# A change to a kernel

A Trainium2 kernel in raw Bass. Each change is traced through the code before it is run; then its result is given, and at the end why.

## The inputs

From the reference program:

~~~python
D_MODEL = 1024
BATCH = 1
SEQ = 512
DEPTH = 2
CHUNK = 64
N_EVEN = (DEPTH + 1) // 2
N_ODD = DEPTH // 2
EPS = 1e-6
POOL_WIDTH = D_MODEL // 2
POOL_WINDOWS = (2, 4, 8, 16)
POOL_N_GROUPS = len(POOL_WINDOWS)
POOL_GROUP = POOL_WIDTH // POOL_N_GROUPS
ATT_HEAD_DIM = 64
ATT_HEADS = (D_MODEL // 2) // ATT_HEAD_DIM
ATT_WIDTH = ATT_HEADS * ATT_HEAD_DIM
ATT_PREV_CHUNKS = 8
REL_CLIP = 256
MIX_IN = POOL_WIDTH + 3 * ATT_WIDTH
MIX_OUT = POOL_WIDTH + ATT_WIDTH
SSM_EXPAND = 2
SSM_D_INNER = SSM_EXPAND * D_MODEL
SSM_HEAD_DIM = 64
SSM_HEADS = SSM_D_INNER // SSM_HEAD_DIM
SSM_GROUPS = 8
SSM_HEADS_PER_GROUP = SSM_HEADS // SSM_GROUPS
SSM_D_STATE = 128
SSM_D_CONV = 4
SSM_CONV_DIM = SSM_D_INNER + 2 * SSM_GROUPS * SSM_D_STATE
SSM_IN = SSM_D_INNER + SSM_CONV_DIM + SSM_HEADS
DT_MIN = 0.001
DT_MAX = 0.1
MOE_GROUPS = 4
MOE_EXPERTS_PER_GROUP = 8
MOE_EXPERTS = MOE_GROUPS * MOE_EXPERTS_PER_GROUP
MOE_TOP_K = 2
MOE_D_FF = D_MODEL // 8
CTX_LEN = 256
GRID_W = 64
def setup_inputs(seed=0):
    out = dict(first_inputs(seed))
    for name, value in second_inputs(seed + 1).items():
        if name != "x":
            out[name + "_2"] = value
    return out
def setup_inputs(seed=0):
    import zlib
    import numpy as np
    out = dict(_drawn_inputs(seed))
    spreads = {}
    factors = {'rel_bias': 3.024,
     'ssm_conv_b': 3.513,
     'moe_b_group': 4.255,
     'moe_b_expert': 4.02,
     'cf_conv_b_2': 8.0,
     'cf_ln_b_2': 8.0,
     'att_sink_2': 8.0}
    for name, (base, spread) in spreads.items():
        noise = np.random.default_rng([zlib.crc32(name.encode()), seed]).standard_normal(out[name].shape)
        drawn = base * np.exp(spread * noise) if base else spread * noise
        out[name] = jnp.asarray(drawn.astype(out[name].dtype))
    for name, factor in factors.items():
        out[name] = (out[name] * factor).astype(out[name].dtype)
    return out
~~~

## The kernel

This version passes the check below. Parts that the changes do not touch are left out, as marked.

~~~python
from contextlib import ExitStack, contextmanager
import concourse.bass as bass
from concourse import mybir
F32 = mybir.dt.float32
ALU = mybir.AluOpType
ACT = mybir.ActivationFunctionType
AX = mybir.AxisListType.X
P = 128
S = 512
L = 256
D = 1024
KD = D // P
EPS = 1e-6
RING = 8
# ... lines 15 to 58 left out
class Count:
    def __init__(self, eng, key, sems, old, new):
        self.eng, self.key, self.sems, self.old, self.new = eng, key, sems, old, new
        self.n, self.local = {}, {}
        self.loop_name, self.i, self.last = None, None, None
    def landing(self, key, name):
        return self._bump(key, 16, name)
    def step(self, name=None):
        return self._bump(self.key, 1, name)
# ... lines 68 to 70 left out
        at = (key, self.loop_name, book[key])
# ... lines 72 to 77 left out
    def _value(self, at, lag=0):
# ... lines 79 to 85 left out
    def at(self, name, lag=0):
        return self._value(self.old[name], lag) if self.old else 1
    def own(self):
        return self._value(self.last)
    def doer(self, name):
        return self.sems(self.old[name][0] if self.old else self.key)
# ... lines 92 to 94 left out
        self.local, self.last = {}, None
# ... lines 96 to 102 left out
        self.last = (self.key, None, self.n.get(self.key, 0)) if self.n.get(self.key) else None
class Ring:
    def __init__(self, lane):
        self.lane, self.n, self.l, self.parts, self.cut = lane, 0, 0, [], None
    def next(self):
        if self.lane.loop_name is None:
            n = self.n
            self.n += 1
            if self.cut is None:
                return n % RING, ("use", n), self._flat(n - RING), 0
            slot = (n - self.cut) % RING2
            back = n - RING2 if n - RING2 >= self.cut else self.cut - 1 - (self.cut - 1 - slot) % RING
            return slot, ("use", n), self._flat(back), 0
        loop, l = self.lane.loop_name, self.l
        self.l += 1
        per = self.lane.old.get(("ring", loop), RING)
        back, lag = (l - RING, 0) if l >= RING else (l - RING + per, 1)
        return (self.n + l) % RING, ("use", loop, l), ("use", loop, back), lag
    def _flat(self, n):
        for start, per, count, loop in self.parts:
            if start <= n < start + per * count:
                return ("use", loop, (n - start) % per)
        return ("use", n) if n >= 0 else None
# ... lines 126 to 129 left out
    def leave(self, loop, count):
        self.lane.new[("ring", loop)] = self.l
# ... lines 132 to 134 left out
def program(nc, a, out, upto, old, new):
    ctx = ExitStack()
    with ctx:
# ... lines 138 to 147 left out
        ring = sb("ring", [P, RING, KD, P])
# ... lines 149 to 157 left out
        w_sum = ring[:, RING2:RING, :, :].rearrange("p a k n -> p (a k) n")
# ... lines 159 to 173 left out
        tensor_done, scalar_done, vector_done, gpsimd_done = (
            sems("tensor_done"), sems("scalar_done"), sems("vector_done"), sems("gpsimd_done"))
# ... lines 176 to 188 left out
        weights_landed = [sems(f"weights_{i}") for i in range(RING)]
# ... lines 190 to 203 left out
        for _n, _w in (("zero", 1), ("one", 1), ("warm", 1), ("eps", 1), ("eps2", 1), ("mod", 96), ("mod2", 96), ("A", 8), ("A2", 8),
# ... lines 205 to 225 left out
        def bank(name):
            return psum[:, old.get(("bank", name), 0), :]
# ... lines 228 to 300 left out
        held.append([ring[:, i].rearrange("p k n -> p (k n)") for i in (RING2, RING2 + 1)]
# ... lines 302 to 304 left out
        spare_tiles = [ring[:, 0:3].rearrange("p a k n -> p (a k n)"), ring[:, 3:6].rearrange("p a k n -> p (a k n)"),
# ... lines 306 to 309 left out
        CTX_FIRST = [("att_k", 0), ("att_v", 0), ("att_q", 0)]
        CTX_LAST = [("att_q", 1), ("att_q", 2), ("att_q", 3), ("cf_g", 0), ("cf_a", 0)]
# ... lines 312 to 378 left out
        pT_context = w_sum.rearrange("p m n -> p (m n)")[:, 2 * S:4 * S].rearrange("p (a b) -> p a b", b=S)
# ... lines 380 to 421 left out
        COL = dict(ret_q=0, ret_k=512, ret_v=1024, ret_z=1536, sc_b=2048, sc_c=2560, sc_x=3072, sc_z=3584, cf_a=4096,
                   cf_g=4608, cf_z=5120, att_q=5632, att_k=6144, att_v=6272, att_z=6400, gates=6912)
        KEYS = (("att_k", 0), ("att_v", 0))
        def first_pairs(l):
            cf = lambda c: (("cf_g", l, c), ("cf_a", l, c))
            q = lambda c: (("att_q", l, c), ("att_q", l, c + 1))
            return [cf(0), q(0), cf(1), q(2), cf(2), cf(3)]
# ... lines 429 to 441 left out
        def pairs(l):
            return first_pairs(l) + late_pairs(l)
        def after(a):
            some = first_pairs(a[1]) if a[0] in ("cf_g", "att_q") else late_pairs(a[1])
# ... lines 446 to 452 left out
        def before_sums(a):
            order = [p[0] for l in range(2) for p in pairs(l) if (p[0][0] == "by") == (a[0] == "by")]
            i = order.index(a)
            return order[i - 1] if i else None
        def depth(a):
            return 2 if a[0] == "by" else 4
        def sum_tile(a):
            return by_sum if a[0] == "by" else w_sum
        def blocks(a):
            if a[0] == "att_q" or a[0] in ("cf_g", "cf_a") and not ctx_here(*a):
# ... lines 463 to 468 left out
        def cu_parts(l, c, h):
            row = cu[c][:, 15:15 + S].rearrange("p (b h n) -> p h b n", h=2, n=P)[:, h]
            return [(row, 0, 2)] + ([(cu[c][:, 15 + CO + P * h:15 + CO + P * h + P].unsqueeze(1), 2, 3)] if ctx_here("cf_g", l, c) else [])
        def half4(t, h):
            return t.rearrange("p k n -> p (k n)").rearrange("p (j h n) -> p h j n", h=2, n=P)[:, h]
        def pair_dst(a):
            n, l, c = a[0], a[1], a[2]
            return {"ret_q": (rq, ("rq", l, c)), "ret_k": (rk, ("rk", l, c)), "ret_v": (rv, ("rv", l, c)),
                    "sc_c": (sc_in[:, 0, :], ("sc_cc", l, c)), "sc_x": (sc_in[:, 1, :], ("sc_xx", l, c)),
                    "sc_b": (sc_in[:, 0, :], ("sc_bb", l, c)), "att_q": (q_[:, c % 4, :], ("q_raw", l, c))}.get(n, (None, None))
# ... lines 479 to 494 left out
        def jobname(*x):
            return ("job",) + x
# ... lines 497 to 522 left out
        def _(eng):
            pe = Count(eng, "tensor_done", sems, old, new)
# ... lines 525 to 527 left out
            def job(*name):
                name = jobname(*name)
                if pe.loop_name is None:
# ... lines 531 to 537 left out
                    if b in held:
                        eng.wait_ge(pe.doer(("free",) + held[b]), pe.at(("free",) + held[b]))
                else:
# ... lines 541 to 543 left out
                    if b in st["in"]:
                        eng.wait_ge(pe.doer(("free",) + st["in"][b]), pe.at(("free",) + st["in"][b]))
                    else:
                        last = old.get(("lastjobs", pe.loop_name), {})
                        if b in last:
                            eng.wait_ge(pe.doer(("free",) + last[b]), pe.at(("free",) + last[b], lag=1))
# ... lines 550 to 553 left out
            def take(name=None):
                slot, use, _, _ = slots.next()
                if name is not None:
                    new[("slot", name)] = slot
                    new[("use", name)] = use
                eng.wait_ge(weights_landed[slot], pe.at(("landed",) + use))
                return ring[:, slot], ("freed",) + use
# ... lines 561 to 574 left out
            def pair(a, b, src, ready=None, between=None):
                nb = blocks(a)
                wa, used_a = take(a)
                wb, used_b = take(b)
# ... lines 579 to 585 left out
                low = lambda h: lambda k: flat(T3_first[:, k, :], nb) if h and a[0] in ("cf_g", "att_q") else halved(src[:, k, :], h, nb)
                high = lambda h: lambda k: halved(src[:, kd_ + k, :], h, nb)
                total = lambda j: lambda k: flat(T_[:, j, k, :], nb)
                s = lambda j: sum_tile(a)[:, kd_ * j:kd_ * j + kd_, :]
                x, x_full = job(*b, "0")
                if ready == "m":
                    for c in range(4):
                        eng.wait_ge(vector_done, pe.at(("mrg", a[1], c)))
# ... lines 594 to 600 stand in the diff
                        eng.wait_ge(vector_done, pe.at(("mrg", a[1], c)))
                w, w_full = job(*a, "0")
                product(w, wa[:, kd_:2 * kd_, :], high(0), True, ("P2", a))
# ... lines 604 to 626 stand in the diff
                    eng.wait_ge(vector_done, pe.at(("T4", ready, a[1])))
                product(x, wb[:, kd_:2 * kd_, :], total(2), False, [x_full, used_a, used_b])
            quads = {}
            def quad_part(q, kp):
                if kp == 0:
                    quads[q] = job("quad", q)
# ... lines 633 to 650 left out
            def norm_sum(name, src_n=KD, c=False, x=True):
# ... lines 652 to 661 left out
                for k in range(src_n):
# ... lines 663 to 672 left out
                    last = [("sq_used", name, k)]
                    if k == src_n - 1:
                        last.append(bc[1] if c else bx[1])
                    mm.then_inc(tensor_done, pe.step(last))
# ... lines 677 to 846 left out
            two = {}
# ... lines 848 to 855 left out
            def pair_head(g, n):
                a_, b_ = pair_jobs(g, n)
                wa, wb = take(("wa", g, n)), take(("wb", g, n))
                x = job(*b_[1:])
                half_product(x[0], wa[0][:, 0:4, :], low(0), True, ("Q1", g, n))
                w = job(*a_[1:])
                half_product(w[0], wa[0][:, 4:8, :], high(0), True, ("Q2", g, n))
                two[g, n] = wa, wb, x
            def pair_middle(g, n, beside=None):
                sums, st_ = pair_sum_tile(g, n), "A" if g == "A" else "ssm"
                wa, wb, x = two[g, n]
                z = job("ssm_z", g, n)
                eng.wait_ge(gpsimd_done, pe.at(("S1", "ssm", g, n)))
# ... lines 869 to 871 left out
                eng.wait_ge(gpsimd_done, pe.at(("S2", "ssm", g, n)))
                eng.wait_ge(vector_done, pe.at(("T2", st_)))
                half_product(x[0], sums[:, 4:8, :], total(g, 1), False, ("Q6", g, n))
                eng.wait_ge(scalar_done, pe.at(("copy_3", "ssm", g, n)))
                eng.wait_ge(gpsimd_done, pe.at(("S4", "ssm", g, n)))
                half_product(z[0], sums[:, 8:12, :], high(1), False, ("Q3", g, n))
                eng.wait_ge(scalar_done, pe.at(("copy_2", "ssm", g, n)))
                eng.wait_ge(gpsimd_done, pe.at(("S3", "ssm", g, n)))
                eng.wait_ge(vector_done, pe.at(("T3", st_)))
                half_product(x[0], wb[0][:, 0:4, :], low(1), False, ("Q7", g, n))
                if beside:
                    beside()
            def pair_tail(g, n):
                wa, wb, x = two[g, n]
                eng.wait_ge(vector_done, pe.at(("C22", "ssm", g, n)))
                eng.wait_ge(vector_done, pe.at(("T4", "A" if g == "A" else "ssm")))
                half_product(x[0], wb[0][:, 4:8, :], total(g, 2), False, [x[1], wa[1], wb[1]])
# ... lines 889 to 921 left out
            def scoresA(h):
                po, c = 64 * (h % 2), h // 2
                eng.wait_ge(scalar_done, pe.at(("qkA", c)))
                eng.wait_ge(scalar_done, pe.at(("qkA", 4 + c)))
                for t in range(4):
                    b, full = job("scA", h, t)
                    n = P * (t + 1)
                    nc.tensor.matmul(b[:, 0:n], qk[po:po + 64, c, t * P:(t + 1) * P],
                                            qk[po:po + 64, 4 + c, 0:n], start=True, stop=True).then_inc(tensor_done, pe.step(full))
# ... lines 931 to 936 left out
            for h in range(8):
# ... lines 938 to 950 left out
                po = 64 * (h % 2)
                for t in range(4):
                    mm = nc.tensor.matmul(b[po:po + 64, t * P:S], vTok[:, t, 64 * h:64 * h + 64],
# ... lines 954 to 1074 left out
            if stage_on(6):
                eng.wait_ge(small_landed, pe.at("small"))
                for l in range(2 if upto > 6 else 1):
# ... lines 1078 to 1105 left out
                    for n, q in KEYS:
                        linear((n, l, q), h_, c=l == 1, ready=("b2", l) if n == "att_k" else None)
# ... lines 1108 to 1110 left out
                    for i, (one, two) in enumerate(first_pairs(l)):
# ... lines 1112 to 1204 left out
                    def ret_kv(h):
                        eng.wait_ge(scalar_done, pe.at(("rk_tok", l, h)))
                        eng.wait_ge(gpsimd_done, pe.at(("rv_w", l, h)))
# ... lines 1208 to 1216 left out
                    def ret_out(h):
                        eng.wait_ge(scalar_done, pe.at(("rv_tok", l, h)))
                        eng.wait_ge(vector_done, pe.at(("rsc", l, h)))
                        eng.wait_ge(gpsimd_done, pe.at(("rq_w", l, h)))
# ... lines 1221 to 1289 left out
        def _(eng):
            sp = Count(eng, "sync_none", sems, old, new)
            slots = Ring(sp)
            outstanding = {}
            def put(src, dst=None):
                slot, use, before, lag = slots.next()
# ... lines 1296 to 1298 left out
                eng.dma_start(to, src).then_inc(weights_landed[slot], sp.landing(f"weights_{slot}", ("landed",) + use))
# ... lines 1300 to 1316 left out
            def expert_put(l, *some):
                for e in some:
# ... lines 1319 to 1322 left out
                            eng.wait_ge(tensor_done, sp.at(("full",) + (jobname("ssm", 7, "z1", "x") if l else jobname("cT", KD - 1))))
                    elif e == 2:
                        eng.wait_ge(tensor_done, sp.at(("full",) + jobname("out" + "AM"[l], 0, "x")))
                    elif e == 4:
                        eng.wait_ge(tensor_done, sp.at(("full",) + jobname("quad", QUAD_MOE[l])))
                    elif e == 5:
                        eng.wait_ge(tensor_done, sp.at(("full",) + jobname("h_tok", l, 3, 1)))
# ... lines 1330 to 1334 left out
                    elif e % HELD == 4:
                        eng.dma_start(ring[:, RING2:RING2 + 2].rearrange("p s k n -> p (s k n)"), w[:, 0:2 * D]).then_inc(expert_landed[4], sp.landing("expert_4", None))
# ... lines 1337 to 1417 left out
        def _(eng):
            ac = Count(eng, "scalar_done", sems, old, new)
# ... lines 1420 to 1429 left out
            def evac(job_, out_, n=S, rows=None, name=None):
                j = jobname(*job_)
                eng.wait_ge(ac.doer(("full",) + j), ac.at(("full",) + j))
# ... lines 1433 to 1437 left out
                eng.wait_ge(tensor_done, ac.at(("full",) + j))
                act(out_, bank(j)[:, 0:n], ACT.Tanh, scale=0.5).then_inc(scalar_done, ac.step(name))
            def squares(name, src, wait, n=KD, ctxs=None, first=0):
                for k in range(first, first + n):
                    wait(k)
                    prev = sq_state["hist"]
                    if len(prev) >= 2:
                        eng.wait_ge(ac.doer(("sq_used",) + prev[-2]), ac.at(("sq_used",) + prev[-2]))
                    if n == 1 and prev:
                        eng.wait_ge(ac.doer(("sq_used",) + prev[-1]), ac.at(("sq_used",) + prev[-1]))
# ... lines 1448 to 1452 left out
            def squares_of(kind, l, first):
                squares(("b2", 1) if kind == "b2" else "fin2", lambda k: xT[:, k, :],
                        lambda k: eng.wait_ge(vector_done, ac.at(("x_new", l + 1, k))), n=2, first=first,
# ... lines 1456 to 1465 left out
                    eng.wait_ge(tensor_done, ac.at(("full",) + j))
# ... lines 1467 to 1497 left out
                    eng.wait_ge(tensor_done, ac.at(("full",) + jobname("turn", QUAD_ORDER[QUAD_ORDER.index(q) - 1])))
# ... lines 1499 to 1534 left out
                eng.wait_ge(tensor_done, ac.at(("full",) + j))
# ... lines 1536 to 1546 left out
            for h in range(8):
                for t in range(4):
                    j = jobname("ptA", h, t)
                    eng.wait_ge(tensor_done, ac.at(("full",) + j))
                    if h >= 1:
                        eng.wait_ge(tensor_done, ac.at(("full",) + jobname("oA", h - 1)))
# ... lines 1553 to 1556 left out
                po = 64 * (h % 2)
                evac(("oA", h), aT[po:po + 64, 4 + h // 2, :], rows=(po, po + 64), name=("oA_c", h))
# ... lines 1559 to 1581 left out
                        eng.wait_ge(tensor_done, ac.at(("full",) + j))
# ... lines 1583 to 1601 left out
            if stage_on(3):
# ... lines 1603 to 1611 left out
                act(dtT[0:32, 1, :], dtT[0:32, 1, :], ACT.Ln, bias=col("one", rows=32)).then_inc(scalar_done, ac.step("dt_ln"))
# ... lines 1613 to 1627 left out
                def z_gate(g, zz):
# ... lines 1629 to 1631 left out
                    eng.wait_ge(ac.doer(("full",) + j), ac.at(("full",) + j))
# ... lines 1633 to 1648 left out
                        eng.wait_ge(tensor_done, ac.at(("full",) + j))
# ... lines 1650 to 1686 left out
                eng.wait_ge(tensor_done, ac.at(("full",) + j))
# ... lines 1688 to 1699 left out
                eng.wait_ge(tensor_done, ac.at(("full",) + j))
                act(rstd[:, 0:S], bank(j), ACT.Ln, bias=col("eps2"), scale=1.0 / D).then_inc(scalar_done, ac.step(("free",) + j))
                j = jobname("ss", "fin1", "x")
                eng.wait_ge(tensor_done, ac.at(("full",) + j))
# ... lines 1704 to 1707 left out
            if stage_on(6):
# ... lines 1709 to 1714 left out
                act(col("lgt", 0, 16), col("lgt", 0, 16), ACT.Ln, bias=col("one")).then_inc(scalar_done, ac.step("lgt"))
                zn = {"n": 0}
                def z_tanh_halves(z, order):
# ... lines 1718 to 1721 left out
                    for tag in order:
                        j = jobname(*z, tag)
                        eng.wait_ge(ac.doer(("full",) + j), ac.at(("full",) + j))
                        act(halved(zt(n), int(tag), nb), flat(bank(j), nb), ACT.Tanh, scale=0.5).then_inc(scalar_done, ac.step(("zt", n, tag)))
                def copies(a, b, beside=None):
                    w = blocks(a) * P
                    last = before(a)
                    x, z = bank(jobname(*b, "0")), bank(jobname(*a, "1"))
                    eng.wait_ge(tensor_done, ac.at(("P1", a)))
                    if last:
                        eng.wait_ge(vector_done, ac.at(("C22", last)))
# ... lines 1733 to 1735 left out
                    eng.wait_ge(tensor_done, ac.at(("P6", a)))
                    if last:
                        eng.wait_ge(vector_done, ac.at(("C12", last)))
                    copy(part_sum[:, 1, 0:w], x[:, 0:w]).then_inc(scalar_done, ac.step(("copy_2", a)))
                    eng.wait_ge(tensor_done, ac.at(("P5", a)))
# ... lines 1741 to 1746 left out
                    eng.wait_ge(tensor_done, ac.at(("full",) + j))
                    copy(halved(dst, 0, nb), flat(bank(j), nb)).then_inc(scalar_done, ac.step([("free",) + j, name + ("0",)]))
                for l in range(2 if upto > 6 else 1):
# ... lines 1750 to 1755 left out
                    for (n, q), to, name in zip(KEYS, (k_raw, v_raw), ("k_raw", "v_raw")):
# ... lines 1757 to 1762 left out
                    def cf_tanh(c):
                        eng.wait_ge(vector_done, ac.at(("cu_free", l, c)))
                        for h in range(2):
                            j = jobname("cf_g", l, c, "01"[h])
                            eng.wait_ge(ac.doer(("full",) + j), ac.at(("full",) + j))
# ... lines 1768 to 1777 left out
                    if cx:
                        eng.wait_ge(vector_done, ac.at(("cu_free", 0, 0)))
                        j = jobname("cf_g", 0, 0, "c")
                        eng.wait_ge(tensor_done, ac.at(("full",) + j))
                        act(cu[0][:, 15 + CO:15 + CO + L], bank(j)[:, 0:L], ACT.Tanh, scale=0.5).then_inc(scalar_done, ac.step([("free",) + j, ("cf_t", 0, 0, "c")]))
                    for i, (one, two) in enumerate(first_pairs(l)):
                        copies(one, two, beside=v_tok_out if i == 0 else None)
                        if one[0] == "cf_g":
                            cf_tanh(one[2])
                        else:
                            evac_half(two)
# ... lines 1789 to 1803 left out
                            eng.wait_ge(tensor_done, ac.at(("full",) + j))
# ... lines 1805 to 1811 left out
                        eng.wait_ge(tensor_done, ac.at(("full",) + jn))
# ... lines 1813 to 1822 left out
                            eng.wait_ge(tensor_done, ac.at(("full",) + jobname("av", l, rounds[r - 2][0])))
# ... lines 1824 to 1827 left out
                            eng.wait_ge(tensor_done, ac.at(("full",) + jn))
# ... lines 1829 to 1845 left out
                    def ret_decay(h):
# ... lines 1847 to 1850 left out
                        else:
                            eng.wait_ge(gpsimd_done, ac.at(("rq_w", l, h - 1)))
# ... lines 1853 to 1895 left out
                    for k in range(4):
                        eng.wait_ge(vector_done, ac.at(("cf_nd", l, k)))
                        if k == 0:
                            for pn, pk in sq_state["hist"]:
                                eng.wait_ge(ac.doer(("sq_used", pn, pk)), ac.at(("sq_used", pn, pk)))
# ... lines 1901 to 1919 left out
                    def gate_tanh(m, c, i, order):
# ... lines 1921 to 1925 left out
                        for tag in order:
                            j = jobname("gate", l, c, i, tag)
                            eng.wait_ge(ac.doer(("full",) + j), ac.at(("full",) + j))
# ... lines 1929 to 1949 left out
        def _(eng):
            ve = Count(eng, "vector_done", sems, old, new)
# ... lines 1952 to 1962 left out
            def full(*name):
                j = jobname(*name)
                eng.wait_ge(ve.doer(("full",) + j), ve.at(("full",) + j))
                return bank(j), ("free",) + j
            def landed(name):
                slot = old.get(("slot", name), 0)
                eng.wait_ge(weights_landed[slot], ve.at(("landed",) + old.get(("use", name), ("use", 0))))
                return ring[:, slot]
            def w_sums(a, b):
                wa, wb = landed(a), landed(b)
                last = before_sums(a)
                kd_, to = depth(a), sum_tile(a)
                if last:
                    eng.wait_ge(tensor_done, ve.at(("P5", last)))
                    eng.wait_ge(tensor_done, ve.at(("P6", last)))
                tt(to[:, 0:kd_, :], wb[:, 0:kd_, :], wb[:, kd_:2 * kd_, :], ALU.add).then_inc(vector_done, ve.step(("S1", a)))
                eng.wait_ge(vector_done, ve.own())
                tt(to[:, kd_:2 * kd_, :], to[:, 0:kd_, :], wa[:, 0:kd_, :], ALU.subtract).then_inc(vector_done, ve.step(("S2", a)))
                tt(wb[:, 0:kd_, :], wa[:, 0:kd_, :], wb[:, 0:kd_, :], ALU.subtract).then_inc(vector_done, ve.step(("S3", a)))
            def w_sum_4(a, b):
                slot = old.get(("slot", a), 0)
                last = before_sums(a)
                kd_, to = depth(a), sum_tile(a)
                if last:
                    eng.wait_ge(tensor_done, ve.at(("P3", last)))
                eng.wait_ge(vector_done, ve.at(("S2", a)))
                tt(to[:, 2 * kd_:3 * kd_, :], ring[:, slot, kd_:2 * kd_, :], to[:, kd_:2 * kd_, :], ALU.subtract).then_inc(vector_done, ve.step(("S4", a)))
            def combine(a, b, mid=None, late=None):
                nb = blocks(a)
                w = nb * P
                nxt = after(a)
                dst, name = pair_dst(a)
                ja0, ja1, jb0, jb1 = jobname(*a, "0"), jobname(*a, "1"), jobname(*b, "0"), jobname(*b, "1")
                eng.wait_ge(tensor_done, ve.at(("P2", a)))
                eng.wait_ge(scalar_done, ve.at(("copy_1", a)))
                if a[0] == "ret_q" and a[2]:
                    eng.wait_ge(gpsimd_done, ve.at(("rq_w", a[1], a[2] - 1)))
                to = flat(bank(ja0), nb) if dst is None else halved(dst, 0, nb)
                tt(to, flat(bank(ja0), nb), flat(part_sum[:, 0, :], nb), ALU.add).then_inc(vector_done, ve.step(
# ... lines 2002 to 2008 stand in the diff
                dst_b, name_b = pair_dst(b)
                to = flat(bank(jb1), nb) if dst_b is None else halved(dst_b, 1, nb)
                tt(to, flat(bank(jb0), nb), flat(part_sum[:, 0, :], nb), ALU.add).then_inc(vector_done, ve.step(
                    [("C22", a), ("full",) + jb1 if dst_b is None else name_b + ("1",)]))
                if late:
                    late()
                eng.wait_ge(tensor_done, ve.at(("P3", a)))
# ... lines 2016 to 2022 stand in the diff
                back = lambda x: x.rearrange("p (j r) -> p r j", r=4)
                if q < 6:
                    tt(back(col("mod", 16 * q, 16)), b[:, 0:16].rearrange("p (r j) -> p r j", j=4),
                       back(V("ada_b", 16 * q, 16)), ALU.add).then_inc(vector_done, ve.step([free, ("quad", q)]))
                    return
                bv = b[:, 0:32].rearrange("p (r v j) -> p r v j", v=2, j=4)
# ... lines 2029 to 2059 left out
            v.memset(col("one"), 1.0).then_inc(vector_done, ve.step())
# ... lines 2061 to 2071 left out
            eng.wait_ge(tensor_done, ve.at(("full",) + jobname("xT", KD - 1)))
# ... lines 2073 to 2078 left out
            def half_sums(to, st_):
                tt(to[:, 0], half(0, 1), half(0, 0), ALU.subtract).then_inc(vector_done, ve.step(("T1", st_)))
                eng.wait_ge(vector_done, ve.own())
                tt(to[:, 1], half(4, 1), to[:, 0], ALU.subtract).then_inc(vector_done, ve.step(("T2", st_)))
                eng.wait_ge(vector_done, ve.own())
                tt(to[:, 2], half(4, 0), to[:, 1], ALU.subtract).then_inc(vector_done, ve.step(("T4", st_)))
            def half_sum_3(st_):
                tt(half(0, 1), half(4, 1), half(0, 1), ALU.subtract).then_inc(vector_done, ve.step(("T3", st_)))
# ... lines 2087 to 2105 left out
            eng.wait_ge(tensor_done, ve.at(("full",) + jobname("inA", 1, "x")))
# ... lines 2107 to 2109 left out
            def pooling(g):
# ... lines 2111 to 2126 left out
                tt(other[:, 0:16], other[:, 16:32], src[:, 16:32], ALU.subtract).then_inc(vector_done, ve.step())
                stt(other[:, 32:16 + S], cur[:, 32:16 + S], 1.0 / WIN[g], src[:, 32:16 + S], ALU.mult, ALU.subtract).then_inc(vector_done, ve.step())
# ... lines 2129 to 2149 left out
                        eng.wait_ge(tensor_done, ve.at(("full",) + jobname("ptA", h - 2, t)))
# ... lines 2151 to 2188 left out
            def route(l):
# ... lines 2190 to 2200 left out
                tt(r1[:, :, 0:4], G, bc(m, 4), ALU.subtract).then_inc(vector_done, ve.step())
# ... lines 2202 to 2235 left out
                tt(rs_[:, 4, :], rs_[:, 3, :], rs_[:, 2, :], ALU.subtract).then_inc(vector_done, ve.step(("top2", l)))
# ... lines 2237 to 2258 left out
                tt(e_col[0:32, 3:4], e_col[0:32, 2:3], e_col[0:32, 1:2], ALU.subtract).then_inc(vector_done, ve.step())
# ... lines 2260 to 2277 left out
                tt(in_one[:, :, :], passed[:, :, 0:STEPS], passed[:, :, 1:STEPS + 1], ALU.subtract).then_inc(vector_done, ve.step())
# ... lines 2279 to 2357 left out
            if stage_on(3):
# ... lines 2359 to 2377 left out
                            eng.wait_ge(tensor_done, ve.at(("full",) + jobname("cb", g - 1, 3)))
# ... lines 2379 to 2412 left out
                def arg(h, t):
# ... lines 2414 to 2417 left out
                    ts(g_seg[:, h % 4, SOFF[t]:SOFF[t] + S - t * P], acs_b[:, h % 2, t * P:S],
                       dtTok[:, t, 32 + h:33 + h], 0.0, ALU.subtract, ALU.min).then_inc(vector_done, ve.step(("arg", h)))
# ... lines 2420 to 2468 left out
                        eng.wait_ge(tensor_done, ve.at(("full",) + jobname("ssm", 0, "z1", "x")))
# ... lines 2470 to 2558 left out
            if stage_on(6):
# ... lines 2560 to 2562 left out
                stt(col("lg", 0, 16), col("small", 0, 16), 0.0, col("lgt", 0, 16), ALU.min, ALU.subtract).then_inc(vector_done, ve.step())
# ... lines 2564 to 2581 left out
                for l in range(2 if upto > 6 else 1):
# ... lines 2583 to 2585 left out
                    if l:
                        modulated(("b2", l), V("norm_w_2", 8 * l, 8), M2(1, 0, 8), lambda k: M2(0, k), lambda k: xT[:, k, :],
                                  ctx_part=(M2(1, 0, 8, 1), lambda k: M2(0, k, 1, 1)))
                    lo0, lo1 = half4(hT[:, 0:4, :], 0), half4(hT[:, 0:4, :], 1)
                    hi0, hi1 = half4(hT[:, 4:8, :], 0), half4(hT[:, 4:8, :], 1)
                    rows_of = lambda j: T_sum[:, j].rearrange("p k (b n) -> p (k b) n", n=P)
                    eng.wait_ge(vector_done, ve.own())
# ... lines 2593 to 2602 stand in the diff
                            v.memset(cu[c][:, o:o + 15], 0.0).then_inc(vector_done, ve.step([("cu_free", l, c)]))
                    if cx:
                        x_between()
                    cw = lambda k, c: V(f"cf_conv_w_2{'ab'[l]}", 4 * k + c)
                    def glu(c):
                        for h in (1, 0):
                            eng.wait_ge(scalar_done, ve.at(("cf_t", l, c, "01"[h])))
# ... lines 2610 to 2629 left out
                    eng.wait_ge(ve.doer(("sq_used", ("b2", l), KD - 1)), ve.at(("sq_used", ("b2", l), KD - 1)))
# ... lines 2631 to 2642 left out
                    first = first_pairs(l)
# ... lines 2644 to 2648 left out
                    combine(*first[0], late=rotate_k)
                    glu(0)
                    taps(3)
                    combine(*first[1], mid=lambda: taps(3))
                    taps(4 if cx else 7)
                    combine(*first[2], mid=lambda: taps(6 if cx else 3), late=lambda: (rotate_q(0), rotate_q(1)))
                    glu(1)
                    taps(3 if cx else 1)
                    combine(*first[3], mid=lambda: taps(3))
                    taps(4 if cx else 7)
                    combine(*first[4], mid=lambda: taps(6 if cx else 3), late=lambda: (rotate_q(2), rotate_q(3)))
                    glu(2)
                    taps(3 if cx else 1)
                    combine(*first[5], mid=lambda: taps(6 if cx else 5), late=lambda: taps(3))
                    glu(3)
                    rounds = [(n, j) for n in x_tiles(l) for j in range(2)]
                    def att_max(r, n, j):
# ... lines 2666 to 2670 left out
                            eng.wait_ge(tensor_done, ve.at(("full",) + jobname("pt2", l, *rounds[r - 3], 4)))
# ... lines 2672 to 2689 left out
                        tt(col("stat", 16 * q + 12, 4), sink, col("stat", 16 * q, 4), ALU.subtract).then_inc(vector_done, ve.step(("nm2", l, n, j)))
# ... lines 2691 to 2706 left out
                    for r, (n, j) in enumerate(rounds):
# ... lines 2708 to 2719 left out
                        if r + 2 == len(rounds):
                            w_sums(*todo[0])
                            eng.wait_ge(tensor_done, ve.at(("full",) + jobname("pt2", l, n, j, 4)))
                            tt(rows_of(0), lo1, lo0, ALU.subtract).then_inc(vector_done, ve.step(("T1", "h", l)))
                            eng.wait_ge(vector_done, ve.own())
                            tt(rows_of(1), hi1, rows_of(0), ALU.subtract).then_inc(vector_done, ve.step(("T2", "h", l)))
                    zn["n"] += 4
                    eng.wait_ge(tensor_done, ve.at(("full",) + jobname("att_z", l, *z_parts(l, len(rounds) - 2)[0])))
                    tt(lo1, hi1, lo1, ALU.subtract).then_inc(vector_done, ve.step(("T3", "h", l)))
                    eng.wait_ge(vector_done, ve.own())
                    tt(rows_of(2), hi0, rows_of(1), ALU.subtract).then_inc(vector_done, ve.step(("T4", "h", l)))
                    eng.wait_ge(tensor_done, ve.at(("full",) + jobname("av", l, rounds[-1][0])))
                    w_sum_4(*todo[0])
# ... lines 2733 to 2801 left out
                    def ret_center(h):
                        for tag, o, w in parts(cx):
                            b, free = full("rm", l, h, tag)
                            stt(rnd[:, o:o + w], b[:, 0:w], 1.0 / P, ro[:, o:o + w], ALU.mult, ALU.subtract).then_inc(vector_done, ve.step([free, ("rnd", l, h, tag)]))
# ... lines 2806 to 2837 left out
                    def cf_center():
                        banks = [(o, w) + full("lm", l, tag) for tag, o, w in parts(cx, CO)]
                        for k in range(4):
                            for o, w, b, free in banks:
                                t_ = br[:, 8 + k, o:o + w]
                                stt(t_, b[:, 0:w], 1.0 / (4 * P), t_, ALU.mult, ALU.subtract).then_inc(vector_done, ve.step([("cf_nd", l, k)] + ([free] if k == 3 else [])))
# ... lines 2844 to 2877 left out
                    def merged_sums(k0, k1):
                        eng.wait_ge(vector_done, ve.own())
                        tt(part(1, k0, k1), side(4 + k0, 4 + k1, 1), part(0, k0, k1), ALU.subtract).then_inc(vector_done, ve.step(("T2", "m", l)))
                        tt(side(k0, k1, 1), side(4 + k0, 4 + k1, 1), side(k0, k1, 1), ALU.subtract).then_inc(vector_done, ve.step(("T3", "m", l)))
                        eng.wait_ge(vector_done, ve.own())
                        tt(part(2, k0, k1), side(4 + k0, 4 + k1, 0), part(1, k0, k1), ALU.subtract).then_inc(vector_done, ve.step(("T4", "m", l)))
                    def branch_sums(i):
# ... lines 2885 to 2889 left out
                        tt(to(0), at(0, 1), at(0, 0), ALU.subtract).then_inc(vector_done, ve.step())
                        eng.wait_ge(vector_done, ve.own())
                        tt(to(1), at(2, 1), to(0), ALU.subtract).then_inc(vector_done, ve.step(("T2", ("by", i), l)))
                        tt(at(0, 1), at(2, 1), at(0, 1), ALU.subtract).then_inc(vector_done, ve.step(("T3", ("by", i), l)))
                        eng.wait_ge(vector_done, ve.own())
                        tt(to(2), at(2, 0), to(1), ALU.subtract).then_inc(vector_done, ve.step(("T4", ("by", i), l)))
                    n = 0
                    w_sums(*todo[19])
                    w_sum_4(*todo[19])
                    for i in BY_ORDER:
                        branch_sums(i)
                        for c in (0, 2, 4, 6):
# ... lines 2902 to 2904 left out
                            if n == 30:
                                full("gate", l, 7, i, "0")
                                tt(part(0, 0, 4), side(0, 4, 1), side(0, 4, 0), ALU.subtract).then_inc(vector_done, ve.step(("T1", "m", l)))
# ... lines 2908 to 2956 left out
        def _(eng):
            po = Count(eng, "gpsimd_done", sems, old, new)
            g_ = nc.gpsimd
            def moe(l):
                token_limit, pair_limit, row_limit = eng.to_reg(S - 1), eng.to_reg(2 * S - 1), eng.to_reg(EXPERTS * P - 1)
                def fetch(i):
                    if i >= DEEP:
                        eng.wait_ge(tensor_done, po.at(("rows_used", l, i - DEEP)))
                    s, q = ORDER[i], i % DEEP
                    eng.indirect_dma_start(rows[:, q, :], None, h_dram[l],
                                           bass.IndirectOffsetOnAxis(ap=pair_u[:, 0, s:s + 1], axis=0), bounds_check=token_limit,
                                           oob_is_err=False).then_inc(rows_landed[q], po.landing(f"rows_{q}", ("rows", l, i)))
                def spare(j):
                    if j >= 2:
                        eng.wait_ge(tensor_done, po.at(("step_done", l, STATIC + j - 2)))
                    elif j:
                        eng.wait_ge(tensor_done, po.at(("full",) + jobname("h_tok", l, 3, 1)))
                        eng.wait_ge(vector_done, po.at(("w_slot", l)))
                        if l == 0:
                            g_.memset(spare_tiles[2], 0.0).then_inc(gpsimd_done, po.step())
                            g_.memset(spare_tiles[3], 0.0).then_inc(gpsimd_done, po.step("spare_clear"))
                            eng.wait_ge(gpsimd_done, po.at("spare_clear"))
                    else:
                        eng.wait_ge(tensor_done, po.at(("full",) + jobname("quad", QUAD_MOE[l])))
                    for h in range(2):
                        q = 2 * (j % 2) + h
                        eng.indirect_dma_start(spare_tiles[q], None, a[f"moe_w_{l}"].rearrange("e p n -> (e p) n"),
                                               bass.IndirectOffsetOnAxis(ap=spare_u[:, 2 * j + h:2 * j + h + 1], axis=0),
                                               bounds_check=row_limit,
                                               oob_is_err=False).then_inc(spare_landed[q], po.landing(f"spare_{q}", ("spare", l, j, h)))
                eng.wait_ge(h_rows_stored, 64 * (l + 1))
                eng.wait_ge(vector_done, po.at(("token_u", l)))
                for i in range(DEEP):
                    fetch(i)
                eng.wait_ge(vector_done, po.at(("spare_u", l)))
# ... lines 2992 to 2995 left out
                for i in range(STEPS):
# ... lines 2997 to 2999 left out
                    eng.wait_ge(vector_done, po.at(("y_rows", l, i)))
                    eng.indirect_dma_start(y_dram[l], bass.IndirectOffsetOnAxis(ap=pair_u[:, 1, s:s + 1], axis=0),
                                           y_rows[:, q, :], None, bounds_check=pair_limit,
                                           oob_is_err=False).then_inc(y_stored[q], po.landing(f"y_stored_{q}", ("y_out", l, i)))
                    if s >= STATIC and s + 2 < STEPS:
                        spare(s + 2 - STATIC)
            def pair_sums(g, n):
                to = pair_sum_tile(g, n)
                slot = [old.get(("slot", (w, g, n)), 0) for w in ("wa", "wb")]
                for w, s_ in zip(("wa", "wb"), slot):
                    eng.wait_ge(weights_landed[s_], po.at(("landed",) + old.get(("use", (w, g, n)), ("use", 0))))
                wa, wb = ring[:, slot[0]], ring[:, slot[1]]
                used = pair_before(g, n, 2)
                if used:
                    for q in ("Q5", "Q6", "Q3"):
                        eng.wait_ge(tensor_done, po.at((q,) + used))
                g_.tensor_tensor(to[:, 0:4, :], wb[:, 0:4, :], wb[:, 4:8, :], ALU.add).then_inc(gpsimd_done, po.step(("S1", "ssm", g, n)))
                eng.wait_ge(gpsimd_done, po.own())
                g_.tensor_tensor(to[:, 4:8, :], to[:, 0:4, :], wa[:, 0:4, :], ALU.subtract).then_inc(gpsimd_done, po.step(("S2", "ssm", g, n)))
                eng.wait_ge(gpsimd_done, po.own())
                g_.tensor_tensor(to[:, 8:12, :], wa[:, 4:8, :], to[:, 4:8, :], ALU.subtract).then_inc(gpsimd_done, po.step(("S4", "ssm", g, n)))
                g_.tensor_tensor(wb[:, 0:4, :], wa[:, 0:4, :], wb[:, 0:4, :], ALU.subtract).then_inc(gpsimd_done, po.step(("S3", "ssm", g, n)))
# ... lines 3022 to 3031 left out
            def query_decay(l, h):
                eng.wait_ge(vector_done, po.at(("rq", l, h)))
                eng.wait_ge(scalar_done, po.at(("q_decay", l, h)))
                if h:
                    eng.wait_ge(tensor_done, po.at(("ro_done", l, h - 1)))
                for d in range(2):
                    g_.tensor_tensor(rq_w[:, d, :, :], rq[:, 0:S].rearrange("p (t n) -> p t n", n=P),
                                     q_decay[:, d, :].unsqueeze(1).broadcast_to([P, 4, P]), ALU.mult).then_inc(gpsimd_done, po.step(("rq_w", l, h)))
            def value_decay(l, h):
                eng.wait_ge(scalar_done, po.at(("rv_tok", l, h)))
                eng.wait_ge(vector_done, po.at(("wc", l)))
                if h:
# ... lines 3044 to 3051 stand in the diff
def host_constants():
    import numpy as np
    p = np.arange(P)[:, None]
    t = {}
    t["ident"] = np.eye(P)
    t["causal"] = (np.arange(P)[None, :] >= p) * 1.0
# ... lines 3058 to 3137 left out
~~~

## The check

Each version is built for the chip and then run in the instruction-level simulator with its race detector on. The run must end, and the outputs must be finite and agree with the reference within bounds. A version can fail by a data race, a semaphore race, a deadlock, NaN or inf, wrong values, a read of memory that it has not written, or a refusal by the build. The simulator fills memory that was never written with NaN and refuses most reads of bytes that still belong to an earlier tile.

## Change 1, to the kernel above

~~~diff
--- before.py
+++ after.py
@@ -594,7 +594,7 @@
                 product(x, wa[:, 0:kd_, :], low(0), True, ("P1", a))
                 if ready == "m":
                     z, z_full = job(*a, "1")
-                    eng.wait_ge(vector_done, pe.at(("S1", a)))
+                    eng.wait_ge(pe.doer(("S1", a)), pe.at(("S1", a)))
                     eng.wait_ge(vector_done, pe.at(("T1", ready, a[1])))
                     product(z, s(0), total(0), True, ("P5", a))
                     for c in range(4, 8):
@@ -604,23 +604,23 @@
                 if between:
                     between()
                 eng.wait_ge(scalar_done, pe.at(("copy_1", a)))
-                eng.wait_ge(vector_done, pe.at(("S2", a)))
+                eng.wait_ge(pe.doer(("S2", a)), pe.at(("S2", a)))
                 if ready:
                     eng.wait_ge(vector_done, pe.at(("T2", ready, a[1])))
                 product(x, s(1), total(1), False, ("P6", a))
                 if ready != "m":
                     z, z_full = job(*a, "1")
-                    eng.wait_ge(vector_done, pe.at(("S1", a)))
+                    eng.wait_ge(pe.doer(("S1", a)), pe.at(("S1", a)))
                     product(z, s(0), total(0), True, ("P5", a))
                 if pair_dst(b)[0] is None:
                     job(*b, "1")
                 eng.wait_ge(scalar_done, pe.at(("copy_2", a)))
-                eng.wait_ge(vector_done, pe.at(("S3", a)))
+                eng.wait_ge(pe.doer(("S3", a)), pe.at(("S3", a)))
                 if ready:
                     eng.wait_ge(vector_done, pe.at(("T3", ready, a[1])))
                 product(x, wb[:, 0:kd_, :], low(1), False, ("P7", a))
                 eng.wait_ge(scalar_done, pe.at(("copy_3", a)))
-                eng.wait_ge(vector_done, pe.at(("S4", a)))
+                eng.wait_ge(pe.doer(("S4", a)), pe.at(("S4", a)))
                 product(z, s(2), high(1), False, ("P3", a))
                 eng.wait_ge(vector_done, pe.at(("C22", a)))
                 if ready:
@@ -2002,7 +2002,7 @@
                     [("C11", a), ("full",) + ja0 if dst is None else ("free",) + ja0]))
                 if mid:
                     mid()
-                if nxt:
+                if nxt and nxt[0][0] not in ("cf_g", "att_q"):
                     w_sums(*nxt)
                 eng.wait_ge(tensor_done, ve.at(("P7", a)))
                 eng.wait_ge(scalar_done, ve.at(("copy_3", a)))
@@ -2016,7 +2016,7 @@
                 to = flat(bank(ja1), nb) if dst is None else halved(dst, 1, nb)
                 tt(to, flat(bank(ja1), nb), flat(part_sum[:, 1, :], nb), ALU.add).then_inc(vector_done, ve.step(
                     [("C12", a)] + ([("full",) + ja1] if dst is None else [("free",) + ja1, name])))
-                if nxt:
+                if nxt and nxt[0][0] not in ("cf_g", "att_q"):
                     w_sum_4(*nxt)
             def quad_add(q):
                 b, free = full("turn", q)
@@ -2593,10 +2593,8 @@
                     tt(rows_of(0), lo1, lo0, ALU.subtract).then_inc(vector_done, ve.step(("T1", "first", l)))
                     eng.wait_ge(vector_done, ve.own())
                     tt(rows_of(1), hi1, rows_of(0), ALU.subtract).then_inc(vector_done, ve.step(("T2", "first", l)))
-                    eng.wait_ge(tensor_done, ve.at(("full",) + jobname("att_k", l, 0, "x")))
-                    w_sums(*first_pairs(l)[0])
                     tt(T3_first.rearrange("p k (b n) -> p (k b) n", n=P), hi1, lo1, ALU.subtract).then_inc(vector_done, ve.step(("T3", "first", l)))
-                    w_sum_4(*first_pairs(l)[0])
+                    eng.wait_ge(vector_done, ve.at(("T2", "first", l)))
                     tt(rows_of(2), hi0, rows_of(1), ALU.subtract).then_inc(vector_done, ve.step(("T4", "first", l)))
                     for c in range(4):
                         for o in (0, 15 + S) + ((15 + CO + L,) if cx else ()):
@@ -3044,8 +3042,29 @@
                     eng.wait_ge(tensor_done, po.at(("kv_done", l, h - 1)))
                 for d, t0, t1, c in ((0, 0, 4, 0), (1, 0, 5, 2), (0, 4, 5, 1), (0, 5, 6, 0), (1, 5, 6, 3)):
                     g_.tensor_scalar(rv_w[:, t0:t1, P * d:P * d + P], rv_tok[:, t0:t1, :], col("wc", 4 * c + h), None, ALU.mult).then_inc(gpsimd_done, po.step(("rv_w", l, h)))
+            def first_sums(a, b):
+                slot = [old.get(("slot", w), 0) for w in (a, b)]
+                for w, s_ in zip((a, b), slot):
+                    eng.wait_ge(weights_landed[s_], po.at(("landed",) + old.get(("use", w), ("use", 0))))
+                wa, wb = ring[:, slot[0]], ring[:, slot[1]]
+                last = before_sums(a)
+                if last:
+                    eng.wait_ge(tensor_done, po.at(("P5", last)))
+                    eng.wait_ge(tensor_done, po.at(("P6", last)))
+                else:
+                    eng.wait_ge(tensor_done, po.at(("full",) + jobname("att_k", 0, 0, "x")))
+                g_.tensor_tensor(w_sum[:, 0:4, :], wb[:, 0:4, :], wb[:, 4:8, :], ALU.add).then_inc(gpsimd_done, po.step(("S1", a)))
+                eng.wait_ge(gpsimd_done, po.own())
+                g_.tensor_tensor(w_sum[:, 4:8, :], w_sum[:, 0:4, :], wa[:, 0:4, :], ALU.subtract).then_inc(gpsimd_done, po.step(("S2", a)))
+                g_.tensor_tensor(wb[:, 0:4, :], wa[:, 0:4, :], wb[:, 0:4, :], ALU.subtract).then_inc(gpsimd_done, po.step(("S3", a)))
+                if last:
+                    eng.wait_ge(tensor_done, po.at(("P3", last)))
+                eng.wait_ge(gpsimd_done, po.at(("S2", a)))
+                g_.tensor_tensor(w_sum[:, 8:12, :], wa[:, 4:8, :], w_sum[:, 4:8, :], ALU.subtract).then_inc(gpsimd_done, po.step(("S4", a)))
             if stage_on(6):
                 for l in range(2 if upto > 6 else 1):
+                    for one, two in first_pairs(l):
+                        first_sums(one, two)
                     for h in range(4):
                         query_decay(l, h)
                         value_decay(l, h)
~~~

### Trace

1. Hunks, in order.
- PE `pair`, five waits: S1 (twice), S2, S3, S4 go from `vector_done` to `pe.doer(...)`. Buffers read: `w_sum` or `by_sum`, and the ring slots.
- `combine`: `w_sums(*nxt)` is skipped when the next pair starts with `cf_g` or `att_q`.
- `combine`: `w_sum_4(*nxt)` is skipped in the same case.
- VectorE stage 6: the att_k wait, `w_sums` and `w_sum_4` of `first_pairs(l)[0]` go; a wait on T2 is added before T4.
- GpSimd: new `first_sums` writes `w_sum[:, 0:12]` and `wb[:, 0:4]`, and is called six times per `l` before the decay loop.

2. Which pairs change hands? `first_pairs(l)` gives cf(0), q(0), cf(1), q(2), cf(2), cf(3), six pairs whose first names start with `cf_g` or `att_q`. `after(a)` picks from `first_pairs` for those heads and from `late_pairs` otherwise. The old code made pair 0 in the stage's prologue and pairs 1 to 5 through `nxt`. Both routes are now off for all six, and GpSimd makes exactly these six. `w_sums(*todo[0])` and the later ones stay on VectorE. Each S name therefore has one producer, provided that late heads are neither name; the full late list is left out, but `after` itself separates the two groups by those heads.

3. Do the PE waits follow? `doer(name)` returns `self.sems(self.old[name][0])`, the semaphore under which the name was recorded. `po.step(("S1", a))` bumps `gpsimd_done` for first pairs, and `ve.step` bumps `vector_done` for late ones. `pe.at` gives the value from the same record. All five waits in `pair` are switched, in both the `ready == "m"` branch and the other. The printed VectorE wait on `("S2", a)` sits in `w_sum_4`, which now runs only for late pairs. No printed wait compares a GpSimd count with `vector_done`.

4. First trip, l = 0, pair cf(0): `before_sums` has i = 0 and returns None. GpSimd waits for both landings, then for the full of `att_k, 0, 0, "x"`. Is that the right guard for `w_sum`, which is ring slots RING2 to RING and also takes expert weights by DMA? The old VectorE line waited on the same job when l = 0. PE completes matmuls in program order, as the Trainium skill's TensorE page states, so every earlier PE reader of those slots has finished. Any earlier VectorE or ScalarE user of the region would be in a left-out line; none is printed.

5. Inside one call: S1 reads both halves of `wb` and writes rows 0:4. `po.own()` then waits for S1 before S2 reads rows 0:4 and writes 4:8. S3 overwrites `wb[:, 0:4]`, which S1 read, and S1 is already complete. S4 reads rows 4:8 after the wait on S2 and writes 8:12. The GPSIMD page warns that consecutive Pool instructions do not order different cores. Here every dependency stays in the same partitions and also has a wait.

6. Can pair 1, q(0), overwrite what PE reads for pair 0? S1 and S2 follow the waits on P5 and P6 of cf(0), the readers of rows 0:4 and 4:8. S4 follows P3 of cf(0), the reader of rows 8:12. S3 writes only q(0)'s own `wb`. PE reads `wb[:, 0:4]` in P7 after S3; P1, P2 and the last product read `wa` and `wb[:, 4:8]`, which nobody overwrites. The write-after-write on `w_sum` is ordered by the same P waits.

7. Could a slot be refilled while GpSimd still reads it? The last product of `pair` steps `used_a` and `used_b`. PE has by then waited on S1, S2, S3 and S4, so all four GpSimd instructions are complete before either free event. A weights semaphore cannot advance to its next landing while a GpSimd wait for the present one is pending.

8. Handover to VectorE, cf(3) to `todo[0]`: `w_sums` waits on P5 and P6 of cf(3), and PE issued those after S1 and S2 on `gpsimd_done`. `w_sum_4` waits on P3, which follows S4. `pT_context` takes elements 2S:4S of `w_sum`, rows 8 to 15, so it overlaps S4's rows. Its attention use follows the first pairs on PE, and the retained `av` full wait precedes `w_sum_4`. The writer of `pT_context` is left out, but its data comes from PE work behind all P3 products of the first pairs.

9. Handover back, l = 1: the first call's `last` is the final non-`by` pair of l = 0. GpSimd waits on its P5, P6 and P3, which followed VectorE's sums. The literal `att_k, 0, 0` is not reached, because `last` exists. Starting earlier than layer 1's att_k harms nothing printed: the former users of rows 0:12 are that pair's sums.

10. Is there a cycle? For l = 0, GpSimd needs only landings and P5, P6, P3 of the preceding first pair before it reaches `query_decay`. P3 of pair i needs S1 to S4 of pair i and copies, never anything of pair i+1. C22 of pair i on VectorE no longer needs any S of i+1. Fetching pair 5 needs slots freed by earlier pairs, not `rq_w`. For l = 1, the wait on the last l = 0 pair comes after all four `query_decay` and `value_decay` calls of l = 0, so ret heads are served. The chain moves forward.

11. What did VectorE's removed waits carry? They were the att_k full, two landings and P5/P6/P3 of `last`. T3 and T4 read `hT`, whose writes are covered by the `own()` before T1. T4 reads `rows_of(1)` from T2, and the new wait on T2 supplies that. `rows_of(2)` at l = 1 was last read by the final product of the l = 0 out pairs, and the norm feeding `modulated` needs their results.

12. Can `T3_first` or the `cu` memsets now hit a live tile? They may run before att_k ends. The norm results used for `hT` already place VectorE behind earlier PE phases; what remains is PE work between norm and att_k, reading mainly `hT` and the ring. At l = 1, `T3_first` was last read by P7 of l = 0's first pairs, long complete. The allocation of `T3_first` and `cu` is left out, so no overlap is shown and none is assumed.

13. Legality: all new operands are SBUF fp32 views `[P, 4, 128]`, as `pair_sums` gives the same engine; no PSUM is touched. The arithmetic is identical: wb0+wb1, minus wa0, wa1 minus that, wa0-wb0. No new space is taken.

14. Weighing: no fault follows from the printed lines. The riskiest new access is GpSimd's S1 write into `w_sum` at l = 0, closed by the att_k full wait, and after it by P5/P6/P3. The residual risk is the lost att_k wait ahead of `T3_first` and `cu`, whose placement is unseen. The forecast is a pass.

Verdict before the run: it passes the check (chance of passing: 75 in 100).

### Result

The version failed with a data race.

~~~text
RaceCondition: Single-core race (core 0)
WRITE(ring) without proper synchronization with prior op READ(ring) which is DVE instruction #2458, but this WRITE is only synchronized with DVE instructions through #2456.
Prior Instruction I-22756 : DVE TensorTensor wait:S[vector_done]>=2374 out=[dt.float32@ring_set+7168:[[8192, 128], [1, 512]]] in=[dt.float32@ring_set+4608:[[8192, 128], [1, 512]], dt.float32@ring_set+6656:[[8192, 128], [1, 512]]] op=AluOpType.subtract  update:S[vector_done]++1
Current Instruction I-25860 :  PL TensorTensor wait:S[gpsimd_done]>=167 out=[dt.float32@ring_set+6656:[[8192, 128], [1, 512]]] in=[dt.float32@ring_set+6144:[[8192, 128], [1, 512]], dt.float32@ring_set+2048:[[8192, 128], [1, 512]]] op=AluOpType.subtract  update:S[gpsimd_done]++1
~~~

## Trying a fix

DVE #2458 is `w_sum_4` of layer 0's last pair that is not `by`: it reads `w_sum` rows 4:8 (ring+6656) and writes rows 8:12 (ring+7168). The PL instruction is S2 of layer 1's first pair in `first_sums`, writing ring+6656. Its chain reaches DVE #2456 only. P5 and P6 follow S1 and S2 of the old pair; PE waits for S4 just before P3, and `first_sums` waits for P3 only after issuing S2. Queue order covered this while VectorE made both sums; the move to `first_sums` lost it, and step 9 missed it. S2 needs P3 of `last` first, as `pair_sums` takes Q3 beside Q5 and Q6. In the other direction, `combine` already waits for cf(3)'s P3 before `w_sums(*todo[0])`.

~~~diff
--- before.py
+++ after.py
@@ -3052,4 +3052,5 @@
                     eng.wait_ge(tensor_done, po.at(("P5", last)))
                     eng.wait_ge(tensor_done, po.at(("P6", last)))
+                    eng.wait_ge(tensor_done, po.at(("P3", last)))
                 else:
                     eng.wait_ge(tensor_done, po.at(("full",) + jobname("att_k", 0, 0, "x")))
@@ -3058,6 +3059,4 @@
                 g_.tensor_tensor(w_sum[:, 4:8, :], w_sum[:, 0:4, :], wa[:, 0:4, :], ALU.subtract).then_inc(gpsimd_done, po.step(("S2", a)))
                 g_.tensor_tensor(wb[:, 0:4, :], wa[:, 0:4, :], wb[:, 0:4, :], ALU.subtract).then_inc(gpsimd_done, po.step(("S3", a)))
-                if last:
-                    eng.wait_ge(tensor_done, po.at(("P3", last)))
                 eng.wait_ge(gpsimd_done, po.at(("S2", a)))
                 g_.tensor_tensor(w_sum[:, 8:12, :], wa[:, 4:8, :], w_sum[:, 4:8, :], ALU.subtract).then_inc(gpsimd_done, po.step(("S4", a)))
~~~

P3 of `last` comes after PE's wait on that pair's S4, so S2 is ordered after DVE #2458. Moving the wait adds no count or space. No cycle follows: P3 of a pair needs its own S1 to S4 and copies, and `combine` no longer makes the next first pair's sums. A later fault in layer 1, such as `T3_first` or `cu` without the att_k wait, may still be hidden. A pass is likely. Chance of passing: 82 in 100.

The patched version passed the check.

The pass confirms that the race is gone; the patched version was not run on a chip. "Queue order covered this" is imprecise: VectorE's `ve.own()` wait before S2 counted the earlier S4. The patch cures the fault but adds more order than needed: S1, S2 and S3 of every first pair with a `last` now wait for P3, although only S2 of layer 1's first pair needs it.

## Why change 1 failed

The rule, that two engines' accesses to the same bytes must be ordered when at least one of them writes, comes from the message. Before the change, VectorE's `ve.own()` wait before S2 counted S4, and its wait for layer 1's att_k also followed the old pair's P3. The Trainium skill's architecture overview calls unsynchronised engine access a real hazard. A late S4 on a chip would take layer 1's sums and give wrong products.

The trace in hindsight. Step 9 failed. It said that GpSimd "waits on its P5, P6 and P3, which followed VectorE's sums", without asking which write each wait precedes. Its claim that starting earlier than layer 1's att_k "harms nothing printed" fails too: that job comes behind the old pair's P3 on PE, so the wait for it would have covered S4. Step 6 had checked rows 4:8 only against PE, although S4 also reads them, through `w_sum[:, 4:8, :]` on Pool and `to[:, kd_:2 * kd_, :]` on VectorE. Step 11's list of VectorE's removed waits is incomplete: it leaves out the `ve.own()` wait in `w_sums`, the one that counted S4, and the wait on S2 in `w_sum_4`. Step 10's "only" leaves out the att_k full wait at l = 0, which does not change its result.

Moving six pairs per layer to Pool removed the own-count cover at both handovers, and only the one from VectorE to Pool had nothing else in its place. Between two Pool pairs `po.own()` still gives it.

Step 8 reached a true result but left out the wait that protects rows 4:8. Its P3 wait in `w_sum_4` comes after VectorE's S2 has overwritten those rows; the earlier P3 wait in `combine(*first[5])` is what orders Pool's S4 before that S2. Step 14 is false where it says that no fault follows from the printed lines; it rests on the same P waits as step 9.

To carry over. When producers of a shared scratch tile are split between two engines, list the producers' own reads and writes of the tile as well as the consumer's reads. Check at each handover that the waits before each overwrite cover those accesses, since the old engine's own-count wait no longer does.
